# A change to a kernel

A Trainium2 kernel in raw Bass. Each change is traced through the code before it is run; then its result is given, and at the end why.

## The inputs

From the reference program:

~~~python
D_MODEL = 2048
BATCH = 1
SEQ = 256
DEPTH = 1
EPS = 1e-6
HEAD_DIM = 128
GLA_HEADS = 4
GLA_DK = 64
GLA_DV = 128
GLA_GATE_RANK = 16
GLA_TAU = 16.0
GLA_CHUNK = 64
DIL_HEADS = 12
DIL_PATTERNS = ((128, 1), (512, 4), (2048, 16))
ROPE_THETA = 500000.0
ROPE_DIM = HEAD_DIM // 4
MASK_VALUE = -1e30
PEER_HEADS = 8
PEER_NKEYS = 128
PEER_NEXPERTS = PEER_NKEYS * PEER_NKEYS
PEER_QDIM = 256
PEER_TOPK = 16
PEER_TOKEN_BLOCK = 128
GLA_QK_W = GLA_HEADS * GLA_DK
GLA_V_W = GLA_HEADS * GLA_DV
DIL_W = DIL_HEADS * HEAD_DIM
MIX_W = GLA_V_W + DIL_W
IN_SPLITS = (GLA_QK_W, GLA_QK_W, GLA_V_W, GLA_GATE_RANK, GLA_GATE_RANK, GLA_V_W, DIL_W, DIL_W, DIL_W)
IN_W = sum(IN_SPLITS)
DEPTH_2 = 2
EXPAND = 2
D_INNER = EXPAND * D_MODEL
PLE_DIM = 256
N_MIXERS = 2
POOL_WINDOWS = (2, 4, 8, 16)
N_POOL_GROUPS = len(POOL_WINDOWS)
POOL_GROUP_DIM = D_INNER // N_POOL_GROUPS
LRU_HEADS = 16
LRU_BLOCK = D_INNER // LRU_HEADS
CONV_WIDTH = 4
LRU_C = 8.0
RMS_EPS = 1e-6
def setup_inputs(seed=0):
    out = dict(first_inputs(seed))
    for name, value in second_inputs(seed + 1).items():
        if name != "x":
            out[name + "_2"] = value
    return out
def setup_inputs(seed=0):
    import zlib
    import numpy as np
    out = dict(_drawn_inputs(seed))
    spreads = {}
    factors = {'gla_bias_f': 3.072,
     'gla_bias_b': 2.828,
     'gla_out_g': 10.739,
     'q_norm_g': 6.163,
     'k_norm_g': 5.665,
     'conv_b_2': 3.192,
     'lru_ba_2': 61.381,
     'lru_bx_2': 36.427,
     'g_ple_in_2': 15.799,
     'norm2_g': 9.599,
     'g_post_2': 3.086,
     'pool_b_2': 3.018,
     'pool_scale_2': 4.132,
     'g_ple_out_2': 3.058}
    for name, (base, spread) in spreads.items():
        noise = np.random.default_rng([zlib.crc32(name.encode()), seed]).standard_normal(out[name].shape)
        drawn = base * np.exp(spread * noise) if base else spread * noise
        out[name] = jnp.asarray(drawn.astype(out[name].dtype))
    for name, factor in factors.items():
        out[name] = (out[name] * factor).astype(out[name].dtype)
    return out
~~~

## The kernel

This version passes the check below. Parts that the changes do not touch are left out, as marked.

~~~python
# ... lines 1 to 3 stand in the diff
FR = mybir.dt.float32r
U32 = mybir.dt.uint32
ALU = mybir.AluOpType
ACT = mybir.ActivationFunctionType
AX = mybir.AxisListType
T = 256
D = 2048
KD = 16
NRAW = 3
# ... lines 13 to 19 left out
VECS = [
    ("norm1_g", 16), ("norm2_g", 16), ("gla_bias", 4), ("gla_out_g", 4), ("q_norm_g", 1), ("k_norm_g", 1),
    ("g_pre_2", 32), ("g_post_2", 32), ("g_ple_in_2", 32), ("g_ple_out_2", 32),
    ("pool_b_2", 32), ("pool_scale_2", 32), ("conv_w_2", 128), ("conv_b_2", 32),
# ... lines 24 to 41 left out
C_L = [C_U1 + 56]
C_O = [C_L[0] + 80]
C_E = [C_O[0] + 32]
C_G = [C_E[0] + 2]
C_L.append(C_G[0] + 16)
C_O.append(C_L[1] + 72)
# ... lines 48 to 53 stand in the diff
    def __init__(self, sem, names):
        self.sem, self.names, self.k = sem, list(names), 0
        self.value = {n: i + 1 for i, n in enumerate(self.names)}
        assert len(self.value) == len(self.names)
    def one(self, name):
        assert self.names[self.k] == name, (name, self.names[self.k])
        self.k += 1
        return 1
    def at(self, name):
        return self.value[name]
def build(nc, d, out):
    place = {"at": 640}
    def put(name, shape, dt=F32):
        size = 4
        for x in shape[1:]:
            size *= x
        t = nc.alloc_sbuf_tensor_at(name, shape, dt, offset=place["at"])
        place["at"] += (size + 31) // 32 * 32
        assert place["at"] <= 229368, (name, place["at"])
        return t
    def sem(name):
        return nc.alloc_semaphore(name)
# ... lines 76 to 89 left out
    TMP = put("TMP", [128, 2, T])
    SP8 = put("SP8", [128, 3, 32])
    stream()
    base = place["at"]
# ... lines 94 to 105 left out
    QKV = put("QKV", [128, 3, 3, T])
# ... lines 107 to 136 left out
    ES = SP8[:, 0, 0:16]
    OA = put("OA", [128, 2, NB, 128])
    OB = put("OB", [128, 2, NB, 128])
    place["at"] = peer
    stream()
    CO = put("CO", [128, NC, 2, T], FR)
    place["at"] = base
    P = put("P", [128, 2, 2, T], FR)
    PT = put("PT", [128, 2, T])
    Y = put("Y", [128, 32, 2, T], FR)
    late = place["at"]
# ... lines 148 to 151 left out
    place["at"] = late
    UCS = put("UCS", [128, 2, 4, T])
    ZBS = put("ZBS", [128, 2, 4, T])
    RG = put("RG", [128, 4, T])
# ... lines 156 to 163 stand in the diff
    QY = GA[:, 40:56, :]
    SK = GA[:, 32:40, :].rearrange("p n t -> p (n t)").rearrange("p (c k) -> p c k", c=16)
    SC = GA[:, 56:72, :].rearrange("p n t -> p (n t)").rearrange("p (a c k) -> p a c k", a=2, c=16)
    BB, LS, E1, E2 = (XT[:, 4 * i:4 * i + 4, :] for i in range(4))
# ... lines 168 to 174 left out
    SM = TMP[:, :, :].rearrange("p s (a c) -> p s a c", a=2)
    SB = {0: SB0, 2: GA[:, 56:72, :], 4: OO, 6: EE, 8: OO}
    def vec(name, i=0, p0=0, p1=128):
        o = VOFF[name] + i
        return VEC[p0:p1, o:o + 1]
    order = []
    win = d["w_in"]
    for i in [8] + list(range(8)) + list(range(9, 13)):
        order.append(win[i])
    for h in range(12):
        for j in range(3):
            order.append(win[13 + 12 * j + h])
    order += [d["w_out"][i] for i in range(16)]
    order += [d["w_query"][i] for i in range(16)]
# ... lines 189 to 193 left out
    order += down_part(0) + up_part(0) + down_part(1) + up_part(1)
    w2 = d["w_in_2"]
    for g in range(4):
        order += [w2[8 * g + i] for i in range(8)]
        for hf in range(2):
            order += [w2[32 + 8 * g + 4 * hf + i] for i in range(4)]
            order += [d["pool_w"][4 * g + 2 * hf + i] for i in range(2)]
    for l in range(2):
        if l == 1:
            for g in range(8):
# ... lines 204 to 211 stand in the diff
    s_vec = sem("vec_landed")
    s_xt = [sem(f"xt_landed{i}") for i in range(4)]
    s_const = {n: sem(n + "_landed") for n in ("ones", "ident", "bias", "gmask", "rope", "rot", "scan", "gla_up",
                                              "iota", "sub_keys", "inv")}
# ... lines 216 to 224 left out
    s_used = sem("chunk_used")
    s_ah, s_al = sem("a_high_made"), sem("a_low_made")
    s_sq = sem("square_made")
# ... lines 228 to 234 left out
    s_zsig, s_zm = sem("z_sigmoid_made"), sem("z_multiplied")
    s_gsig, s_gm = sem("gate_sigmoid_made"), sem("gate_multiplied")
    s_om, s_eg, s_em = sem("o_scaled"), sem("e_times_gain"), sem("e_scaled")
    s_ev, s_eva = sem("evacuated_dve"), sem("evacuated_act")
    bank, need, EV, EVA = {}, {}, {}, {}
    held = {}
    def plan(key, b, by, value):
        bank[key], need[key] = b, held.get(b)
        held[b] = (by, value)
# ... lines 244 to 250 left out
    def plan_dve(key, b):
        nonlocal n_ev
        n_ev += 1
        EV[key] = n_ev
        plan(key, b, s_ev, n_ev)
    for c in range(C_GLA, C_WO):
        plan_dve(c, 5 if c == C_GLA + 3 else c % 3)
    for c in range(C_WO, C_D0):
        plan_dve(c, c % 4)
    for p in range(2):
        for c in range(C_DOWN[p], C_DOWN[p] + PARTS[p][1]):
            plan_dve(c, c % 4)
        for q in range(8):
            n_ev += 1
            EV["up", p, q] = n_ev
            plan(("up", p, q), up_bank(p, q), s_ev, n_ev)
    for l in range(2):
        k = 0
        for c in range(C_L[l], C_O[l]):
            x = (c - C_L[l]) % (9 if l else 20)
            if l == 0 and x in (12, 13, 18, 19):
                for o in range(2):
                    plan_dve((c, o), k % 4)
                    k += 1
# ... lines 275 to 289 stand in the diff
    a_free = {1: C_WO, 2: C_U1, 3: C_O[0], 4: C_L[1], 5: C_O[1]}
    PIECES = [(0, 2), (2, 4), (4, 8), (8, 12), (12, 16)]
    LAST_PIECES = [(0, 4), (4, 8), (8, 12), (12, 14), (14, 16)]
    def two(names):
# ... lines 294 to 296 left out
    ad_n = two(("nq", "nk", "r1", "r2", "r3", "sm", "mx", "rc", "m0", "m1", "hi", "lo"))
    AP = [Steps(sem(f"att_pe{w}"), ap_n[w]) for w in range(2)]
    AA = [Steps(sem(f"att_act{w}"), aa_n[w]) for w in range(2)]
    AD = [Steps(sem(f"att_dve{w}"), ad_n[w]) for w in range(2)]
    GP = Steps(sem("gla_pe"), ["up", "vt0", "vt1", "kt0", "kt1"] + [(x, k) for k in range(3) for x in ("sp", "st")]
               + [(x, h) for h in range(4) for x in ("sc0", "sc1", "o", "ss")])
    GS = Steps(sem("gla_act"), ["abs", "exp", "ln", "E1", "E2", "DC", "vn0", "vn1", "kn0", "kn1"]
               + [(x, h) for h in range(4) for x in ("er", "ot", "sq", "ln", "rs")])
    GL = Steps(sem("gla_dve"), ["z", "ls0", "ls", "scan", "bl", "rv", "bb", "ks"]
# ... lines 306 to 309 left out
    TP = Steps(sem("topk_pe"), [("sc", q, a) for q in range(4) for a in range(2)] + [("tr", a) for a in range(2)])
    TS = Steps(sem("topk_act"), [("sc", q, a) for q in range(4) for a in range(2)]
               + [x for a in range(2) for x in (("ex", a), ("ix", a, 0), ("ix", a, 1), ("ix", a, 2))])
    TD = Steps(sem("topk_dve"), [(s, a, hc) for q in range(4) for a in range(2) for hc in range(4 * q, 4 * q + 4)
# ... lines 314 to 339 left out
            coef_used[n_coef[p, i]] = C_UP[p] + i + 1
    L0 = Steps(sem("pool_dve"), ["up0"]
               + [x for g in range(4) for x in
                  [y for i in range(8) for y in [("s", g, i, k) for k in range(g + 1)]
# ... lines 344 to 355 stand in the diff
            e.dma_start(XT[:, 4 * i:4 * i + 4, :], x4[:, 4 * i:4 * i + 4, :]).then_inc(s_xt[i], 16)
        p2 = d["p_2"].rearrange("p (l k t) -> p l k t", l=2, k=2)
        piece(0)
        for c in range(NCH):
            if c >= NRAW:
                e.wait_ge(s_lo, c - NRAW + 1)
            e.dma_start(RAW[:, c % NRAW, :], order[c]).then_inc(s_raw[c % NRAW], 16)
# ... lines 363 to 399 left out
    def summed(e, m):
# ... lines 401 to 404 left out
        if m == 2:
            e.wait_ge(s_ev, EV["up", 1, 0])
# ... lines 407 to 433 left out
    def gla_pe(e, s):
        if s == 0:
            e.wait_ge(s_r, 2)
            e.wait_ge(s_ev, EV[C_GLA])
# ... lines 438 to 442 left out
        if s in (7, 8):
            src, nm = ((GV, "vt"), (KS, "kt"))[s - 7]
            if s == 7:
                e.wait_ge(s_const["ident"], 16)
                e.wait_ge(GL.sem, GL.at("z"))
                e.wait_ge(s_ev, EV[C_GLA + 8])
            else:
                e.wait_ge(GL.sem, GL.at(("ks", 3)))
            for hf in range(2):
                if s == 8:
                    e.wait_ge(GS.sem, GS.at(f"vn{hf}"))
# ... lines 454 to 457 left out
                ins.then_inc(GP.sem, GP.one(f"{nm}{hf}"))
# ... lines 459 to 543 left out
                e.wait_ge(AD[1 - w].sem, AD[1 - w].at(("lo", h - 1)))
# ... lines 545 to 585 left out
    def pe_out(e):
        n = 0
        for i in range(3):
            e.wait_ge(s_lo, C_WO + i + 1)
            wait_bank(e, C_WO + i)
            if i == 0:
                e.wait_ge(GS.sem, GS.at(("rs", 3)))
                e.wait_ge(GL.sem, GL.at(("lo", 3)))
            for k in range(12):
                if k >= 4 and i == 0:
                    e.wait_ge(AD[k % 2].sem, AD[k % 2].at(("lo", k - 4)))
# ... lines 597 to 612 left out
        for i in range(3):
            for k in range(12, 16):
                if i == 0:
                    e.wait_ge(AD[k % 2].sem, AD[k % 2].at(("lo", k - 4)))
# ... lines 617 to 630 left out
    def topk_pe(e, q, a):
        if q == 0 and a == 0:
            e.wait_ge(s_const["sub_keys"], 16)
        e.wait_ge(s_ev, EV[C_Q + 4 * q + 3])
# ... lines 635 to 641 left out
        ins.then_inc(TP.sem, TP.one(("sc", q, a)))
    def topk_index_pe(e, a):
        e.wait_ge(TD.sem, TD.at(("g2", a)))
        e.wait_ge(TS.sem, TS.at(("ix", 0, 2) if a else ("sc", 3, 1)))
# ... lines 646 to 690 left out
    def pe_pool(e):
        c0 = C_L[0]
        entering(e, 2, 2, c0)
        for g in range(4):
            for x in range(20):
                c = c0 + 20 * g + x
                if x in (12, 13, 18, 19):
                    e.wait_ge(L0.sem, L0.at(("lo", g, 7)))
# ... lines 699 to 706 left out
                        pass
    def wait_y(e, l, k):
        if l == 0:
            e.wait_ge(L0.sem, L0.at(("ly", k // 8, k % 8)))
# ... lines 711 to 729 stand in the diff
                e.wait_ge(s_lo, c + 1)
                for b in range(16):
                    ins = block(e, psum(("o", l, i)), c, b, Y, 16 * hf + b, hf == b == 0, hf == 1 and b == 15)
                ins.then_inc(s_used, 1)
# ... lines 734 to 749 left out
        c0, m = C_G[l], 5 + 4 * l
# ... lines 751 to 755 left out
    def pe_lru(e):
        c0 = C_L[1]
        entering(e, 6, 4, c0)
        for g in range(8):
            for x in range(9):
                c = c0 + 9 * g + x
                if x == 8:
# ... lines 763 to 765 left out
                    else:
                        e.wait_ge(RA.sem, RA.at(("ig", g - 1)))
                    for hh in range(2):
                        for ax in range(2):
                            for o in range(2):
                                for k in range(2):
                                    if ax == o == 0:
                                        e.wait_ge(L1.sem, L1.at(("lo", g, 2 * hh + k)))
# ... lines 774 to 780 left out
        e.wait_ge(RA.sem, RA.at(("ig", 6)))
# ... lines 782 to 795 left out
    def hi(e, c):
# ... lines 797 to 799 left out
        e.activation(WH[:, c % NSPL, :], RAW[:, c % NRAW, :], ACT.Copy).then_inc(s_hi, 1)
    def hi_to(e, c):
        while at_hi["n"] <= min(c, NCH - 1):
            hi(e, at_hi["n"])
            at_hi["n"] += 1
    def square(e, m, k, src):
# ... lines 806 to 811 left out
        e.activation(dst, src, ACT.Square).then_inc(s_sq, 1)
    def a_high(e, N, k, gain):
        if k == 0 and N:
            e.wait_ge(s_used, a_free[N])
        e.activation(A[:, k, 0, :], XT[:, k, :], ACT.Copy, scale=gain).then_inc(s_ah, 1)
    def norm(e, m):
# ... lines 818 to 823 left out
        e.activation(R[:, :], BANK[4][:, 0:T], ACT.Ln, bias=vec("eps"), scale=1.0 / D).then_inc(s_r, 1)
        e.wait_ge(s_r, 2 * m + 1)
        e.activation(R[:, :], R[:, :], ACT.Exp, scale=-0.5).then_inc(s_r, 1)
    def gla_act(e, s):
        if s == 1:
# ... lines 829 to 831 left out
            e.activation(E1[:, :, :], LS[:, :, :], ACT.Exp, scale=-1.0).then_inc(GS.sem, GS.one("exp"))
            e.wait_ge(GS.sem, GS.at("exp"))
            e.activation(E2[:, :, :], E1[:, :, :], ACT.Ln, bias=vec("one")).then_inc(GS.sem, GS.one("ln"))
        if s == 4:
            e.wait_ge(GL.sem, GL.at("bb"))
            e.activation(E1[:, :, :], BB[:, :, :], ACT.Exp).then_inc(GS.sem, GS.one("E1"))
            e.activation(E2[:, :, :], BB[:, :, :], ACT.Exp, scale=-1.0).then_inc(GS.sem, GS.one("E2"))
            e.activation(DC[:, :, :], BL[:, :, :], ACT.Exp).then_inc(GS.sem, GS.one("DC"))
        if s in (7, 8):
            dst, nm, pn = ((VN, "vn", "vt"), (KN, "kn", "kt"))[s - 7]
            for hf in range(2):
                e.wait_ge(GP.sem, GP.at(f"{pn}{hf}"))
                e.activation(dst[:, 2 * hf:2 * hf + 2, :, :],
                             BANK[3 + hf][:, :].rearrange("p (m s c) -> p m s c", m=2, s=2),
                             ACT.Copy).then_inc(GS.sem, GS.one(f"{nm}{hf}"))
        if 12 <= s < 28:
            h, w = (s - 12) // 4, (s - 12) % 4
            if w == 0:
                if h == 0:
                    e.wait_ge(GP.sem, GP.at("kt1"))
                e.activation(KS[:, h, :], GR[:, h, :], ACT.Exp, scale=-1.0).then_inc(GS.sem, GS.one(("er", h)))
            if w == 1:
                e.wait_ge(GP.sem, GP.at(("o", h)))
                e.activation(GV[:, h, :], BANK[4][:, 0:T], ACT.Copy).then_inc(GS.sem, GS.one(("ot", h)))
                e.activation(BB[:, h, :], BANK[4][:, 0:T], ACT.Square).then_inc(GS.sem, GS.one(("sq", h)))
# ... lines 857 to 863 left out
            e.wait_ge(GL.sem, GL.at(("lo", 3)))
# ... lines 865 to 883 left out
            e.wait_ge(AD[w].sem, AD[w].at(("mx", h)))
# ... lines 885 to 933 left out
    def act_out(e):
# ... lines 935 to 940 left out
        for n in range(16):
            hi_to(e, C_WO + n + (3 if n < 3 else 2))
            e.wait_ge(s_ev, EV[C_WO + n])
# ... lines 944 to 955 left out
    def topk_scores(e, q, a):
        e.wait_ge(TP.sem, TP.at(("sc", q, a)))
        e.activation(SC[:, a, 4 * q:4 * q + 4, :], BANK[5 + a][:, :].rearrange("p (c k) -> p c k", c=4),
                     ACT.Copy).then_inc(TS.sem, TS.one(("sc", q, a)))
    def gates_out(e, q):
# ... lines 961 to 966 left out
        e.activation(ST[:, s, :, w * NB:w * NB + NB].rearrange("p j t -> p t j"),
                     BANK[5 + q % 2][:, :].rearrange("p (t j) -> p t j", t=NB), ACT.Copy).then_inc(s_gev, 1)
# ... lines 969 to 973 left out
        s, before = r % 2, p0 + 8 * (r - 1)
# ... lines 975 to 980 left out
    def gelu(e, p, jj):
        c = C_DOWN[p] + jj
        e.wait_ge(s_ev, EV[c])
        if p == 0 and jj == 32:
            e.wait_ge(TP.sem, TP.at(("sc", 3, 1)))
# ... lines 986 to 989 left out
        e.activation(GA[:, jj, :], TMP[:, n_gelu[p, jj] % 2, :], ACT.Gelu_apprx_tanh).then_inc(s_gelu, 1)
    def down_act(e, p):
        for jj in range(PARTS[p][1]):
# ... lines 993 to 999 left out
            for a in range(2):
                if p == 0 and c == topk_end[a]:
                    e.wait_ge(TD.sem, TD.at(("g1", a)))
                    e.activation(IX[:, 2, :], IX[:, 2, :], ACT.Exp).then_inc(TS.sem, TS.one(("ex", a)))
                if p == 0 and c == topk_end[a] + 1:
                    e.wait_ge(TP.sem, TP.at(("tr", a)))
                    for x, dst in enumerate((I1T, I2T, GTT)):
                        e.activation(dst[:, a * 128:a * 128 + 128], BANK[7][:, x * 128:x * 128 + 128],
                                     ACT.Copy).then_inc(TS.sem, TS.one(("ix", a, x)))
# ... lines 1009 to 1017 left out
    def coef_hi(e, p, i):
# ... lines 1019 to 1022 left out
        e.activation(CO[:, (k - 1) % NC, 0, :], GA[:, i, :], ACT.Copy).then_inc(s_ch, 1)
# ... lines 1024 to 1039 left out
    def act_softplus(e):
        lam = VEC[:, VOFF["lru_L_2"]:VOFF["lru_L_2"] + 32]
        e.wait_ge(s_vec, 16)
        e.activation(SP8[:, 1, :], lam, ACT.Abs).then_inc(s_sp8[0], 1)
        e.wait_ge(s_sp8[0], 1)
        e.activation(SP8[:, 0, :], SP8[:, 1, :], ACT.Exp, scale=-1.0).then_inc(s_sp8[0], 1)
        e.wait_ge(s_sp8[1], 1)
        e.activation(SP8[:, 2, :], SP8[:, 1, :], ACT.Ln).then_inc(s_sp8[0], 1)
    def act_pool(e):
        c0 = C_L[0]
        for q in range(8):
            e.wait_ge(s_ev, EV["up", 1, q])
            for k in (2 * q, 2 * q + 1):
                a_high(e, 2, k, vec("g_pre_2", k))
            if q == 4:
                hi_to(e, c0 + 2)
        for k in range(KD):
            square(e, 2, k, XT[:, k, :])
        hi_to(e, c0 + 3)
        norm(e, 2)
        act_softplus(e)
        for g in range(4):
            for x in range(20):
                c = c0 + 20 * g + x
                if g or x > 1:
                    hi_to(e, c + 2)
                if x in (8, 9, 10, 11, 14, 15, 16, 17):
                    i = x - 8 if x < 12 else x - 10
                    e.wait_ge(s_ev, EV[c])
# ... lines 1069 to 1090 stand in the diff
        norm(e, m)
    def e_out(e, l, x):
        e.wait_ge(s_used, C_E[l] + x + 1)
        for q in range(4):
            e.activation(EE[:, 8 * x + 2 * q:8 * x + 2 * q + 2, :],
                         BANK[bank["e", l, x, q]][:, :].rearrange("p (a t) -> p a t", a=2), ACT.Copy).then_inc(s_eva, 1)
    def a_high_piece(e, N, done, k0, k1, gain):
        e.wait_ge(s_upd, done)
        for k in range(k0, k1):
            a_high(e, N, k, vec(gain[0], gain[1] + k))
    def act_ple(e, l):
        c0, N, gain = C_G[l], 3 + 2 * l, ("g_ple_in_2", 16 * l)
        hi_to(e, c0)
        a_high_piece(e, N, 10 * l + 1, 0, 2, gain)
        hi_to(e, c0 + 1)
# ... lines 1106 to 1112 left out
    def act_gate(e, l):
        c0, m = C_G[l], 5 + 4 * l
# ... lines 1115 to 1120 left out
        def sig(i):
            e.wait_ge(s_ev, EV[c0 + i])
            e.activation(TMP[:, i % 2, :], TMP[:, i % 2, :], ACT.Sigmoid).then_inc(s_gsig, 1)
# ... lines 1124 to 1126 left out
        def gain(i):
            e.wait_ge(s_sq, 16 * m + i + 1)
            e.activation(EE[:, i, :], EE[:, i, :], ACT.Copy, scale=vec("g_ple_out_2", 16 * l + i)).then_inc(s_eg, 1)
# ... lines 1130 to 1139 left out
        if l == 0:
            for x, (k0, k1) in enumerate(PIECES):
                if x == 1:
                    hi_to(e, c0 + 18)
                a_high_piece(e, 4, 5 + x + 1, k0, k1, ("g_pre_2", 16))
    def recur_act(e, g, x):
        if x == 0:
            e.wait_ge(s_used, C_L[1] + 9 * g + 9)
            if g:
                e.wait_ge(RD.sem, RD.at(("zy", g - 1)))
            for ax, dst, bn, nm in ((0, RG, "lru_ba_2", "rg"), (1, IG, "lru_bx_2", "ig")):
                for hh in range(2):
                    for o in range(2):
                        i = 2 * hh + o
# ... lines 1154 to 1174 stand in the diff
            if k == 10:
                hi_to(e, c0 + 3)
            square(e, 6, k, XT[:, k, :])
        norm(e, 6)
        for g in range(8):
            for x in range(9):
# ... lines 1181 to 1194 stand in the diff
        act_query(e)
        act_peer(e)
        act_pool(e)
        act_oproj(e, 0)
# ... lines 1199 to 1205 left out
    def lo(e, c):
        e.wait_ge(s_hi, c + 1)
        e.tensor_tensor(WL[:, c % NSPL, :], RAW[:, c % NRAW, :], WH[:, c % NSPL, :].bitcast(F32),
                        ALU.subtract).then_inc(s_lo, 1)
    def lo_to(e, c):
        while at_lo["n"] <= min(c, NCH - 1):
            lo(e, at_lo["n"])
            at_lo["n"] += 1
    def a_low(e, N, k, gain):
        e.wait_ge(s_ah, 16 * N + k + 1)
        e.scalar_tensor_tensor(A[:, k, 1, :], XT[:, k, :], gain, A[:, k, 0, :].bitcast(F32), ALU.mult,
                               ALU.subtract).then_inc(s_al, 1)
    def fold(e, m, i):
        S, w = SB[m], 4
        if i < 3:
            e.wait_ge(s_sq, 16 * m + 4 * i + 8)
# ... lines 1222 to 1226 left out
        e.tensor_tensor(S[:, 0:w, :], S[:, 0:w, :], rest, ALU.add).then_inc(s_acc, 1)
    def add_square(e, m, k):
        e.wait_ge(s_sq, 16 * m + k + 1)
        if k == 1:
            e.wait_ge(s_sum, m - 1)
            e.tensor_tensor(ACC[:, :], SQ[:, 0, :], SQ[:, 1, :], ALU.add).then_inc(s_acc, 1)
        elif k > 1:
            e.wait_ge(s_acc, acc0[m] + k - 1)
            e.tensor_tensor(ACC[:, :], ACC[:, :], SQ[:, k % 2, :], ALU.add).then_inc(s_acc, 1)
    def gla_dve(e, s):
        B4 = BB[:, :, :].rearrange("p n (c j) -> p n c j", c=4)
        if s == 0:
            e.wait_ge(GP.sem, GP.at("up"))
            e.wait_ge(s_sq, 16)
# ... lines 1241 to 1244 left out
        if s == 2:
            e.wait_ge(GS.sem, GS.at("ln"))
            e.scalar_tensor_tensor(BB[:, :, :], BB[:, :, :], 0.0, E2[:, :, :], ALU.min, ALU.subtract).then_inc(
# ... lines 1248 to 1296 left out
        if 12 <= s < 28:
            h, w = (s - 12) // 4, (s - 12) % 4
            if w == 0:
                e.wait_ge(s_const["gmask"], 16)
                for tb in range(2):
# ... lines 1302 to 1306 left out
                    e.tensor_tensor(SM[:, tb, 0, :], SM[:, tb, 0, :], SM[:, tb, 1, :], ALU.add).then_inc(
                        GL.sem, GL.one((f"ad{tb}", h)))
            if w == 1:
                e.wait_ge(GS.sem, GS.at(("er", h)))
                e.tensor_scalar(KS[:, h, :], KS[:, h, :], 1.0, None, ALU.add).then_inc(GL.sem, GL.one(("r1", h)))
# ... lines 1312 to 1315 left out
            if w == 3:
                ot = GV[:, h, :]
                e.wait_ge(GS.sem, GS.at(("rs", h)))
                e.scalar_tensor_tensor(ot, ot, vec("gla_out_g", h), BB[:, h, :], ALU.mult, ALU.mult).then_inc(
# ... lines 1320 to 1323 left out
                e.tensor_copy(M[:, h, 0, :], ot).then_inc(GL.sem, GL.one(("hi", h)))
                e.wait_ge(GL.sem, GL.at(("hi", h)))
                e.tensor_tensor(M[:, h, 1, :], ot, M[:, h, 0, :].bitcast(F32), ALU.subtract).then_inc(
                    GL.sem, GL.one(("lo", h)))
    def att_dve(e, x, h):
        w, s = h % 2, h % 3
        S, qk = AD[w], QKV[:, s, 0:2, :]
# ... lines 1331 to 1352 left out
            e.tensor_reduce(A5[:, w, 0], A1[:, w], AX.X, ALU.max, negate=True).then_inc(S.sem, S.one(("mx", h)))
# ... lines 1354 to 1362 left out
            e.tensor_copy(M[:, 4 + h, 0, :], BANK[7][:, 0:T]).then_inc(S.sem, S.one(("hi", h)))
            e.wait_ge(S.sem, S.at(("hi", h)))
            e.tensor_tensor(M[:, 4 + h, 1, :], BANK[7][:, 0:T], M[:, 4 + h, 0, :].bitcast(F32),
                            ALU.subtract).then_inc(S.sem, S.one(("lo", h)))
    def scaled(e, c, dst, m, p1=128):
        e.wait_ge(s_used, c + 1)
        e.wait_ge(s_r, 2 * m + 2)
        e.tensor_tensor(dst, psum(c)[0:p1], R[0:p1, :], ALU.mult).then_inc(s_ev, 1)
# ... lines 1371 to 1444 left out
                    e.wait_ge(TS.sem, TS.at(("sc", q, a)))
# ... lines 1446 to 1509 left out
            e.wait_ge(TS.sem, TS.at(("ex", a)))
# ... lines 1511 to 1556 left out
    def coef_lo(e, p, i):
        k = n_coef[p, i]
        e.wait_ge(s_ch, k)
        e.tensor_tensor(CO[:, (k - 1) % NC, 1, :], GA[:, i, :], CO[:, (k - 1) % NC, 0, :].bitcast(F32),
                        ALU.subtract).then_inc(s_cl, 1)
    def up_dve(e, p):
# ... lines 1563 to 1571 left out
        for q in range(8):
# ... lines 1573 to 1576 left out
            e.tensor_tensor(XT[:, 2 * q:2 * q + 2, :], XT[:, 2 * q:2 * q + 2, :],
                            BANK[up_bank(p, q)][:, :].rearrange("p (a t) -> p a t", a=2), ALU.add).then_inc(s_ev, 1)
# ... lines 1579 to 1586 left out
    def dve_softplus(e):
# ... lines 1588 to 1591 left out
        e.tensor_scalar(Y_, E_, 1.0, None, ALU.add).then_inc(s, 1)
        e.wait_ge(s_sp8[0], 3)
        e.scalar_tensor_tensor(E_, Y_, -1.0, E_, ALU.add, ALU.subtract).then_inc(s, 1)
# ... lines 1595 to 1599 left out
        e.tensor_tensor(M_, M_, E_, ALU.subtract).then_inc(s, 1)
        e.tensor_scalar(Y_, lam, -1.0, 0.0, ALU.mult, ALU.max).then_inc(s, 1)
        e.wait_ge(s, 6)
        e.tensor_tensor(Y_, Y_, M_, ALU.add).then_inc(s, 1)
# ... lines 1604 to 1607 left out
        c0 = C_L[0]
# ... lines 1609 to 1630 left out
    def pool_u(e, g, i, c):
# ... lines 1632 to 1634 left out
        e.wait_ge(s_ev, EV[c])
        src = 0
        for k in range(g + 1):
            dst, sh = 1 + k % 2, 1 << k
            e.tensor_tensor(UP[:, dst, 16:16 + T], UP[:, src, 16:16 + T], UP[:, src, 16 - sh:16 + T - sh],
                            ALU.add).then_inc(L0.sem, L0.one(("s", g, i, k)))
            e.wait_ge(L0.sem, L0.at(("s", g, i, k)))
            src = dst
        e.scalar_tensor_tensor(TMP[:, s, :], UP[:, src, 16:16 + T], 1.0 / w, UP[:, 0, 16:16 + T], ALU.mult,
                               ALU.subtract).then_inc(L0.sem, L0.one(("df", g, i)))
# ... lines 1645 to 1650 left out
        e.tensor_tensor(TMP[:, s, 0:16], UP[:, src, 16:32], UP[:, 0, 16:32], ALU.subtract).then_inc(
            L0.sem, L0.one(("fy", g, i)))
        e.wait_ge(L0.sem, L0.at(("fy", g, i)))
        e.tensor_copy(DD[:, i, 0, :], TMP[:, s, :]).then_inc(L0.sem, L0.one(("hi", g, i)))
        e.wait_ge(L0.sem, L0.at(("hi", g, i)))
        e.tensor_tensor(DD[:, i, 1, :], TMP[:, s, :], DD[:, i, 0, :].bitcast(F32), ALU.subtract).then_inc(
            L0.sem, L0.one(("lo", g, i)))
    def pool_y(e, g, i0, c):
        e.wait_ge(s_used, c + 1)
        for o in range(2):
            i = i0 + o
            n, s = 8 * g + i, i % 2
            e.tensor_scalar(TMP[:, s, :], psum((c, o)), vec("pool_b_2", n), vec("pool_scale_2", n), ALU.add,
                            ALU.mult).then_inc(s_ev, 1)
            e.wait_ge(s_ev, EV[c, o])
            e.wait_ge(s_silu, n + 1)
            e.tensor_tensor(TMP[:, s, :], TMP[:, s, :], ZS[:, i % 4, :], ALU.mult).then_inc(
                L0.sem, L0.one(("zm", g, i)))
            e.wait_ge(L0.sem, L0.at(("zm", g, i)))
            e.tensor_copy(Y[:, n, 0, :], TMP[:, s, :]).then_inc(L0.sem, L0.one(("hy", g, i)))
            e.wait_ge(L0.sem, L0.at(("hy", g, i)))
# ... lines 1672 to 1697 stand in the diff
            e.tensor_tensor(OO[:, k0:k1, :], OO[:, k0:k1, :], R[:, :].unsqueeze(1).broadcast_to([128, k1 - k0, T]),
                            ALU.mult).then_inc(s_om, 1)
            e.wait_ge(s_om, 5 * l + x + 1)
            e.tensor_tensor(XT[:, k0:k1, :], XT[:, k0:k1, :], OO[:, k0:k1, :], ALU.add).then_inc(s_upd, 1)
        def lows(x):
            for k in range(*PIECES[x]):
                a_low(e, 3 + 2 * l, k, vec("g_ple_in_2", 16 * l + k))
# ... lines 1705 to 1707 left out
        lo_to(e, C_G[l])
        lows(0)
        lo_to(e, C_G[l] + 1)
# ... lines 1711 to 1714 left out
        lo_to(e, C_G[l] + 2)
# ... lines 1716 to 1718 left out
    def dve_gate(e, l):
        c0, m = C_G[l], 5 + 4 * l
        def mul(i):
            e.wait_ge(s_gsig, 16 * l + i + 1)
            e.tensor_tensor(EE[:, i, :], EE[:, i, :], TMP[:, i % 2, :], ALU.mult).then_inc(s_gm, 1)
# ... lines 1724 to 1743 left out
        for x, (k0, k1) in enumerate(PIECES if l == 0 else LAST_PIECES):
# ... lines 1745 to 1747 left out
            e.tensor_tensor(XT[:, k0:k1, :], XT[:, k0:k1, :], EE[:, k0:k1, :], ALU.add).then_inc(s_upd, 1)
            if l == 0 and x:
                for k in range(*PIECES[x - 1]):
                    a_low(e, 4, k, vec("g_pre_2", 16 + k))
                if x == 2:
                    lo_to(e, c0 + 18)
        if l == 0:
            for k in range(*PIECES[4]):
                a_low(e, 4, k, vec("g_pre_2", 16 + k))
            fold(e, 6, 0)
            lo_to(e, c0 + 19)
            for i in range(1, 4):
                fold(e, 6, i)
    def recur_dve(e, g, x):
        S, UC, ZB = RD, UCS[:, g % 2], ZBS[:, g % 2]
# ... lines 1763 to 1834 stand in the diff
        topk = topk_dve(e)
        dve_query(e, topk)
        dve_peer(e, topk)
        dve_pool(e)
# ... lines 1839 to 1866 left out
def _layout(np, x):
# ... lines 1868 to 1914 left out
    bias = np.where(cnt > 0, np.log(np.maximum(cnt, 1.0)), -1e30).astype(f)
# ... lines 1916 to 1924 left out
    c2, s2 = np.concatenate([c, c], 0), np.concatenate([-s, s], 0)
# ... lines 1926 to 1947 left out
~~~

## The check

Each version is built for the chip and then run in the instruction-level simulator with its race detector on. The run must end, and the outputs must be finite and agree with the reference within bounds. A version can fail by a data race, a semaphore race, a deadlock, NaN or inf, wrong values, a read of memory that it has not written, or a refusal by the build. The simulator fills memory that was never written with NaN and refuses most reads of bytes that still belong to an earlier tile.

## Change 1, to the kernel above

~~~diff
--- before.py
+++ after.py
@@ -1,3 +1,4 @@
+import itertools
 import concourse.bass as bass
 from concourse import mybir
 F32 = mybir.dt.float32
@@ -48,6 +49,8 @@
 C_E.append(C_O[1] + 32)
 C_G.append(C_E[1] + 2)
 NCH = C_G[1] + 16
+LEAD = [4, 7]
+O_END = [[C_O[l] + (LEAD[l] + i if i < LEAD[l] else 2 * i + 1) for i in range(16)] for l in range(2)]
 C_DOWN = [C_D0, C_D1]
 C_UP = [C_U0, C_U1]
 class Steps:
@@ -156,8 +159,10 @@
     IG = put("IG", [128, 4, T])
     place["at"] = late
     OO = put("OO", [128, 16, T])
+    place["at"] = base + 4096 + 2048
+    YQ = put("YQ", [128, 32, 2, T])
     place["at"] = base
-    UQ = put("UQ", [128, 4 + T])
+    UQ = put("UQ", [128, 2, 4 + T])
     place["at"] = base + 4096 + 2048 + 49152
     EE = put("EE", [128, 16, T])
     BANK = [nc.alloc_psum_tensor(f"PS{i}", [128, 512], F32) for i in range(8)]
@@ -204,8 +209,8 @@
                 order += [w2[64 + 4 * g + i] for i in range(4)]
                 order += [w2[96 + 4 * g + i] for i in range(4)]
                 order += [d["lru_w"][g]]
-        order += [d["w_out_2"][32 * l + 2 * i + c] for c in range(2) for i in range(4)]
-        order += [d["w_out_2"][32 * l + i] for i in range(8, 32)]
+        order += [d["w_out_2"][32 * l + 2 * i + c] for c in range(2) for i in range(LEAD[l])]
+        order += [d["w_out_2"][32 * l + i] for i in range(2 * LEAD[l], 32)]
         order += [d["w_ple"][2 * l + i] for i in range(2)]
         order += [d["w_gate"][16 * l + i] for i in range(16)]
     assert len(order) == NCH, (len(order), NCH)
@@ -275,15 +280,16 @@
             elif l == 0 or x < 8:
                 plan_dve(c, k % 4)
                 k += 1
+        turn = itertools.cycle((0, 1, 2, 3, 5, 6, 7))
         for i in range(16):
-            plan(("o", l, i), i % 4, s_sq, 16 * (3 + 4 * l) + i + 1)
+            plan(("o", l, i), next(turn), s_sq, 16 * (3 + 4 * l) + i + 1)
         for x in range(2):
             for q in range(4):
                 n_eva += 1
                 EVA[l, x, q] = n_eva
-                plan(("e", l, x, q), (5, 6, 7, 0)[q] if x else q, s_eva, n_eva)
+                plan(("e", l, x, q), next(turn), s_eva, n_eva)
         for c in range(C_G[l], C_G[l] + 16):
-            plan_dve(c, c % 4)
+            plan_dve(c, next(turn))
     r_last = {1: (s_ev, EV[C_WO - 1]), 2: (s_ev, EV[C_D1 + 55]), 3: (s_ev, EV[C_L[0] + 77]),
               4: (s_om, 5), 5: (s_ev, EV[C_G[0] + 15]), 6: (s_em, 5), 7: (s_ev, EV[C_L[1] + 70]),
               8: (s_om, 10), 9: (s_ev, EV[C_G[1] + 15])}
@@ -344,12 +350,13 @@
                    + [(s, g, i) for s in ("df", "fx", "fy", "hi", "lo")]]
                   + [(s, g, i) for i in range(8) for s in ("zm", "hy", "ly")]])
     s_silu = sem("silu_made")
-    L1 = Steps(sem("lru_dve"), ["u0"] + [(s, g, i) for g in range(8) for i in range(4)
-                                         for s in ("c3", "c2", "c1", "c0", "hi", "lo")])
-    RD = Steps(sem("recur_dve"), [(x, g) for g in range(8) for x in
-                                  ("ui", "q0", "v0", "q1", "v1", "q2", "v2", "q3", "v3", "mx", "us", "sc", "zy",
-                                   "hi", "lo")])
-    RA = Steps(sem("recur_act"), [(x, g) for g in range(8) for x in ("rg", "ig", "th", "ex", "sr")])
+    RECUR_END = [(0,), (1,), (2, 3), (5, 6), (7,), (8,)]
+    L1 = Steps(sem("lru_dve"), ["u0"] + [(s, g, i) for g in range(8) for j in range(5)
+                                         for s, i in (("lo", j - 1), ("c2", j), ("c1", j), ("c0", j)) if 0 <= i < 4])
+    LA = Steps(sem("lru_act"), [(s, g, i) for g in range(8) for j in range(5)
+                                for s, i in (("c3", j), ("hi", j - 1)) if 0 <= i < 4])
+    RD = Steps(sem("recur_dve"), [(x, g) for g in range(8) for x in ("ui", "v", "us", "sc", "zy", "lo")])
+    RA = Steps(sem("recur_act"), [(x, g) for g in range(8) for x in ("rg", "ig", "th", "ex", "q", "mx", "sr", "hi")])
     def sp_program(e):
         x4 = d["xt"].rearrange("p (k t) -> p k t", k=KD)
         def piece(i):
@@ -711,19 +718,21 @@
         else:
             e.wait_ge(RD.sem, RD.at(("lo", k // 4)))
     def pe_oproj(e, l):
-        c0 = C_O[l]
+        c0, n = C_O[l], LEAD[l]
         for hf in range(2):
-            for i in range(4):
-                c = c0 + 4 * hf + i
+            for i in range(n):
+                c = c0 + n * hf + i
                 if hf == 0:
                     wait_bank(e, ("o", l, i))
+                    if l and i == 4:
+                        e.wait_ge(RA.sem, RA.at(("ig", 7)))
                 e.wait_ge(s_lo, c + 1)
                 for b in range(16):
                     if i == 0:
                         wait_y(e, l, 16 * hf + b)
                     ins = block(e, psum(("o", l, i)), c, b, Y, 16 * hf + b, hf == b == 0, hf == 1 and b == 15)
                 ins.then_inc(s_used, 1)
-        for i in range(4, 16):
+        for i in range(n, 16):
             wait_bank(e, ("o", l, i))
             for hf in range(2):
                 c = c0 + 2 * i + hf
@@ -1069,22 +1078,19 @@
                     e.activation(ZS[:, i % 4, :], ZS[:, i % 4, :], ACT.Silu).then_inc(s_silu, 1)
     def act_oproj(e, l):
         c0, m = C_O[l], 3 + 4 * l
-        if l == 1:
-            hi_to(e, c0 + 2)
-            recur_act(e, 7, 0)
-            recur_act(e, 7, 2)
-            hi_to(e, c0 + 3)
-            recur_act(e, 7, 6)
-        for i in range(4):
-            hi_to(e, c0 + i + 2)
-            if i == 2:
+        for j in range(LEAD[l]):
+            hi_to(e, c0 + j + 2)
+            if l == 1 and j < len(RECUR_END):
+                for x in RECUR_END[j]:
+                    recur_act(e, 7, x)
+            if j == 3:
                 e.wait_ge(s_pt[l], 16)
                 if l:
                     e.wait_ge(s_used, C_E[0] + 2)
                 e.activation(P[:, :, 0, :], PT[:, :, :], ACT.Copy).then_inc(s_ph, 1)
         for i in range(16):
-            for c in ((c0 + 4 + i,) if i < 4 else (c0 + 2 * i, c0 + 2 * i + 1)):
-                hi_to(e, c + 2)
+            c = O_END[l][i]
+            hi_to(e, c + 2)
             e.wait_ge(s_used, c + 1)
             e.activation(OO[:, i, :], psum(("o", l, i)), ACT.Copy, scale=vec("g_post_2", 16 * l + i))
             square(e, m, i, psum(("o", l, i)))
@@ -1154,21 +1160,28 @@
                         ins = e.activation(dst[:, i, :], BANK[4 + 2 * hh + ax][:, o * T:o * T + T], ACT.Sigmoid,
                                            bias=vec(bn, 4 * g + i))
                 ins.then_inc(RA.sem, RA.one((nm, g)))
-        if x == 2:
-            e.wait_ge(RD.sem, RD.at(("ui", g)))
+        if x == 1:
             e.wait_ge(s_sp8[1], 8)
             for i in range(4):
                 n = 4 * g + i
-                ins = e.activation(IG[:, i, :], RG[:, i, :], ACT.Tanh, scale=SP8[:, 1, n:n + 1])
+                ins = e.activation(YQ[:, n, 0, :], RG[:, i, :], ACT.Tanh, scale=SP8[:, 1, n:n + 1])
             ins.then_inc(RA.sem, RA.one(("th", g)))
-            e.wait_ge(RA.sem, RA.at(("th", g)))
             for i in range(4):
                 n = 4 * g + i
                 ins = e.activation(RG[:, i, :], RG[:, i, :], ACT.Exp, scale=SP8[:, 2, n:n + 1])
             ins.then_inc(RA.sem, RA.one(("ex", g)))
-        if x == 6:
-            e.wait_ge(RD.sem, RD.at(("mx", g)))
+        if x == 2:
+            e.wait_ge(RA.sem, RA.at(("ex", g)))
+            e.activation(YQ[:, 4 * g:4 * g + 4, 1, :], RG[:, :, :], ACT.Square).then_inc(
+                RA.sem, RA.one(("q", g)))
+        if x == 3:
+            e.wait_ge(RD.sem, RD.at(("v", g)))
+            e.activation(IG[:, :, :], IG[:, :, :], ACT.Relu).then_inc(RA.sem, RA.one(("mx", g)))
+            e.wait_ge(RA.sem, RA.at(("mx", g)))
             e.activation(IG[:, :, :], IG[:, :, :], ACT.Sqrt).then_inc(RA.sem, RA.one(("sr", g)))
+        if x == 7:
+            e.wait_ge(RD.sem, RD.at(("zy", g)))
+            e.activation(Y[:, 4 * g:4 * g + 4, 0, :], ZBS[:, g % 2], ACT.Copy).then_inc(RA.sem, RA.one(("hi", g)))
     def act_lru(e):
         c0 = C_L[1]
         for k in range(KD):
@@ -1181,14 +1194,24 @@
                 c = c0 + 9 * g + x
                 if g or x > 1:
                     hi_to(e, c + 2)
-                if g:
-                    recur_act(e, g - 1, x)
-                if 4 <= x < 8:
-                    i = x - 4
-                    e.wait_ge(s_ev, EV[c])
+                if 1 <= x < 5:
+                    n = 4 * g + x - 1
+                    e.wait_ge(s_ev, EV[c - 1])
+                    e.activation(UCS[:, g % 2, x - 1, :], UQ[:, n % 2, 4:4 + T], ACT.Identity,
+                                 bias=vec("conv_b_2", n), scale=vec("conv_w_2", 96 + n)).then_inc(
+                        LA.sem, LA.one(("c3", g, x - 1)))
+                if 5 <= x:
+                    i = x - 5
+                    e.wait_ge(s_ev, EV[c - 1])
                     if 4 * g + i >= 2:
                         e.wait_ge(s_zm, 4 * g + i - 1)
                     e.activation(TMP[:, i % 2, :], ZBS[:, g % 2, i, :], ACT.Sigmoid).then_inc(s_zsig, 1)
+                if 2 <= x < 6:
+                    e.wait_ge(L1.sem, L1.at(("c0", g, x - 2)))
+                    e.activation(Y[:, 4 * g + x - 2, 0, :], UCS[:, g % 2, x - 2, :], ACT.Copy).then_inc(
+                        LA.sem, LA.one(("hi", g, x - 2)))
+                if g:
+                    recur_act(e, g - 1, x)
     def act_program(e):
         act_first(e)
         act_out(e)
@@ -1672,26 +1695,21 @@
             e.tensor_tensor(Y[:, n, 1, :], TMP[:, s, :], Y[:, n, 0, :].bitcast(F32), ALU.subtract).then_inc(
                 L0.sem, L0.one(("ly", g, i)))
     def dve_oproj(e, l):
-        c0 = C_O[l]
+        c0, m = C_O[l], 3 + 4 * l
         if l == 1:
-            lo_to(e, c0 + 2)
-            recur_dve(e, 7, 1)
-            recur_dve(e, 7, 4)
-            recur_dve(e, 7, 5)
-            recur_dve(e, 7, 6)
-            lo_to(e, c0 + 3)
-            recur_dve(e, 7, 7)
-            recur_dve(e, 7, 8)
+            z_mult(e, 7, 3)
         for c in range(c0, C_E[l]):
-            if c0 + 6 < c < c0 + 10:
-                add_square(e, 3 + 4 * l, c - c0 - 6)
-            if c > c0 + 10 and (c - c0) % 2:
-                add_square(e, 3 + 4 * l, (c - c0 - 3) // 2)
+            for i in range(1, 16):
+                if O_END[l][i] + 2 == c:
+                    add_square(e, m, i)
             lo_to(e, c + 2)
+            if l == 1 and c - c0 < len(RECUR_END):
+                for x in RECUR_END[c - c0]:
+                    recur_dve(e, 7, x)
             if c == c0 + 3:
                 e.wait_ge(s_ph, l + 1)
                 e.tensor_tensor(P[:, :, 1, :], PT[:, :, :], P[:, :, 0, :].bitcast(F32), ALU.subtract).then_inc(s_pl, 1)
-        add_square(e, 3 + 4 * l, 15)
+        add_square(e, m, 15)
     def dve_ple(e, l):
         def update(x):
             k0, k1 = PIECES[x]
@@ -1763,72 +1781,69 @@
         if x == 1:
             e.wait_ge(RA.sem, RA.at(("ig", g)))
             e.tensor_tensor(UC, UC, IG[:, :, :], ALU.mult).then_inc(S.sem, S.one(("ui", g)))
-        if x in (4, 5):
-            e.wait_ge(RA.sem, RA.at(("ex", g)))
-            for i in (2 * (x - 4), 2 * (x - 4) + 1):
-                if i:
-                    e.wait_ge(S.sem, S.at((f"v{i - 1}", g)))
-                e.tensor_tensor(UQ[:, 4:4 + T], RG[:, i, :], RG[:, i, :], ALU.mult).then_inc(
-                    S.sem, S.one((f"q{i}", g)))
-                e.wait_ge(S.sem, S.at((f"q{i}", g)))
-                e.scalar_tensor_tensor(IG[:, i, :], UQ[:, 4:4 + T], 1.0, IG[:, i, :], ALU.add, ALU.mult).then_inc(
-                    S.sem, S.one((f"v{i}", g)))
-        if x == 6:
-            e.wait_ge(S.sem, S.at(("v3", g)))
-            e.tensor_scalar(IG[:, :, :], IG[:, :, :], 0.0, None, ALU.max).then_inc(S.sem, S.one(("mx", g)))
-        if x == 7:
+        if x == 3:
+            e.wait_ge(RA.sem, RA.at(("q", g)))
+            e.scalar_tensor_tensor(IG[:, :, :], YQ[:, 4 * g:4 * g + 4, 1, :], 1.0, YQ[:, 4 * g:4 * g + 4, 0, :],
+                                   ALU.add, ALU.mult).then_inc(S.sem, S.one(("v", g)))
+        if x == 5:
             e.wait_ge(RA.sem, RA.at(("sr", g)))
             e.tensor_tensor(UC, UC, IG[:, :, :], ALU.mult).then_inc(S.sem, S.one(("us", g)))
             e.wait_ge(S.sem, S.at(("us", g)))
-            for i in range(4):
+            for i in range(2):
+                e.tensor_tensor_scan(IG[:, i, :], RG[:, i, :], UC[:, i, :], 0.0, ALU.mult, ALU.add)
+        if x == 6:
+            for i in range(2, 4):
                 ins = e.tensor_tensor_scan(IG[:, i, :], RG[:, i, :], UC[:, i, :], 0.0, ALU.mult, ALU.add)
             ins.then_inc(S.sem, S.one(("sc", g)))
-        if x == 8:
-            n0 = 4 * g
             e.wait_ge(S.sem, S.at(("sc", g)))
             e.wait_ge(s_zm, 4 * g + 4)
             e.tensor_tensor(ZB, ZB, IG[:, :, :], ALU.mult).then_inc(S.sem, S.one(("zy", g)))
-            e.wait_ge(S.sem, S.at(("zy", g)))
-            e.tensor_copy(Y[:, n0:n0 + 4, 0, :], ZB).then_inc(S.sem, S.one(("hi", g)))
-            e.wait_ge(S.sem, S.at(("hi", g)))
-            e.tensor_tensor(Y[:, n0:n0 + 4, 1, :], ZB, Y[:, n0:n0 + 4, 0, :].bitcast(F32), ALU.subtract).then_inc(
-                S.sem, S.one(("lo", g)))
-    def lru_u(e, g, i, c):
-        UC, n = UCS[:, g % 2], 4 * g + i
-        scaled(e, c, UQ[:, 4:4 + T], 6)
-        e.wait_ge(s_ev, EV[c])
-        e.tensor_scalar(UC[:, i, :], UQ[:, 4:4 + T], vec("conv_w_2", 96 + n), vec("conv_b_2", n), ALU.mult,
-                        ALU.add).then_inc(L1.sem, L1.one(("c3", g, i)))
+        if x == 8:
+            e.wait_ge(RA.sem, RA.at(("hi", g)))
+            e.tensor_tensor(Y[:, 4 * g:4 * g + 4, 1, :], ZB, Y[:, 4 * g:4 * g + 4, 0, :].bitcast(F32),
+                            ALU.subtract).then_inc(S.sem, S.one(("lo", g)))
+    def lru_conv(e, g, i):
+        n = 4 * g + i
+        UC, U = UCS[:, g % 2, i, :], UQ[:, n % 2, :]
         for k in (2, 1, 0):
-            e.wait_ge(L1.sem, L1.at((f"c{k + 1}", g, i)))
-            e.scalar_tensor_tensor(UC[:, i, :], UQ[:, 1 + k:1 + k + T], vec("conv_w_2", 32 * k + n), UC[:, i, :],
-                                   ALU.mult, ALU.add).then_inc(L1.sem, L1.one((f"c{k}", g, i)))
-        e.wait_ge(L1.sem, L1.at(("c0", g, i)))
-        e.tensor_copy(Y[:, n, 0, :], UC[:, i, :]).then_inc(L1.sem, L1.one(("hi", g, i)))
-        e.wait_ge(L1.sem, L1.at(("hi", g, i)))
-        e.tensor_tensor(Y[:, n, 1, :], UC[:, i, :], Y[:, n, 0, :].bitcast(F32), ALU.subtract).then_inc(
+            if k == 2:
+                e.wait_ge(LA.sem, LA.at(("c3", g, i)))
+            else:
+                e.wait_ge(L1.sem, L1.at((f"c{k + 1}", g, i)))
+            e.scalar_tensor_tensor(UC, U[:, 1 + k:1 + k + T], vec("conv_w_2", 32 * k + n), UC, ALU.mult,
+                                   ALU.add).then_inc(L1.sem, L1.one((f"c{k}", g, i)))
+    def lru_low(e, g, i):
+        n = 4 * g + i
+        e.wait_ge(LA.sem, LA.at(("hi", g, i)))
+        e.tensor_tensor(Y[:, n, 1, :], UCS[:, g % 2, i, :], Y[:, n, 0, :].bitcast(F32), ALU.subtract).then_inc(
             L1.sem, L1.one(("lo", g, i)))
+    def z_mult(e, g, i):
+        e.wait_ge(s_zsig, 4 * g + i + 1)
+        ZB = ZBS[:, g % 2, i, :]
+        e.tensor_tensor(ZB, ZB, TMP[:, i % 2, :], ALU.mult).then_inc(s_zm, 1)
     def dve_lru(e):
         c0 = C_L[1]
-        e.memset(UQ[:, 0:4], 0.0).then_inc(L1.sem, L1.one("u0"))
+        e.memset(UQ[:, :, 0:4], 0.0).then_inc(L1.sem, L1.one("u0"))
         e.wait_ge(L1.sem, L1.at("u0"))
         for g in range(8):
-            ZB = ZBS[:, g % 2]
-            def z_mult(i):
-                e.wait_ge(s_zsig, 4 * g + i + 1)
-                e.tensor_tensor(ZB[:, i, :], ZB[:, i, :], TMP[:, i % 2, :], ALU.mult).then_inc(s_zm, 1)
             for x in range(9):
                 c = c0 + 9 * g + x
+                if 1 <= x < 5:
+                    scaled(e, c - 1, UQ[:, (4 * g + x - 1) % 2, 4:4 + T], 6)
+                if 5 <= x:
+                    scaled(e, c - 1, ZBS[:, g % 2, x - 5, :], 6)
+                if 2 <= x < 6:
+                    lru_low(e, g, x - 2)
+                if 6 <= x:
+                    z_mult(e, g, x - 6)
+                if g:
+                    if x == 0:
+                        z_mult(e, g - 1, 3)
+                    recur_dve(e, g - 1, x)
                 if g or x > 1:
                     lo_to(e, c + 2)
-                if g:
-                    recur_dve(e, g - 1, x)
-                if x < 4:
-                    lru_u(e, g, x, c)
-                if 4 <= x < 8:
-                    scaled(e, c, ZB[:, x - 4, :], 6)
-                if x > 4:
-                    z_mult(x - 5)
+                if 1 <= x < 5:
+                    lru_conv(e, g, x - 1)
     def dve_program(e):
         dve_first(e)
         dve_out(e)
~~~

### Trace

Step 1. The hunks in order.
- `itertools` is imported. `LEAD = [4, 7]` and `O_END` give the last chunk of each o output.
- `YQ` is an F32 view at `base+6144`, where `Y` lies. `UQ` becomes two rows of 260 floats.
- The `w_out_2` order follows `LEAD`.
- The o, e and gate outputs take banks from a turn over 0,1,2,3,5,6,7.
- `L1`, `RD` and `RA` get new step lists, and `LA` is new.
- `pe_oproj` leads with `n` outputs and adds a wait on `("ig", 7)`.
- `act_oproj` and `dve_oproj` spread the group 7 recurrence over `RECUR_END`.
- `recur_act` moves tanh to x == 1 into `YQ`, with Square, Relu and the y high part on ACT.
- `act_lru`, `recur_dve`, `lru_conv`, `lru_low`, `z_mult` and `dve_lru` are re-timed.

Step 2. Space. `P` is 4096 B, `PT` 2048 B and `Y` 65536 B, so `YQ` covers `Y` exactly. `UQ` takes 2080 B, inside `P`. `EE` starts at +49152 in `Y`, that is row 24. Nothing grows the total.

Step 3. Chunk order. For l=1 the lead chunks are c0..c0+6 (half 0) and c0+7..c0+13 (half 1), then i=7 at c0+14 and c0+15. `O_END[1]` gives 7, 8, .., 13, 15, .., 31. For l=0 it gives 4..7, 9, .., 31. The weight order uses `2*i+c` and then `2*LEAD[l]` upward, so it agrees.

Step 4. Banks. o0..o6 take 0,1,2,3,5,6,7, and o7 returns to bank 0 and needs `s_sq` of o0. ACT makes that square after `s_used` of c0+7 (l=1), before PE needs it at c0+14. e takes 2,3,5,6 and then 7,0,1,2. The last one reuses the bank of e(0,0), the same distance as before. Do o4..o6 of l=1 meet the lru gates in banks 5..7? `if l and i == 4: e.wait_ge(RA.sem, RA.at(("ig", 7)))` comes before them. At g=0, x=8, PE has already waited for `s_ev` values of lru chunks, later than every gate chunk of l=0.

Step 5. Step lists. DVE at x runs `lru_low(x-2)` then `lru_conv(x-1)`; `L1` with j=x-1 lists lo j-1, c2, c1, c0 of j. ACT at x runs c3 of x-1 and then hi of x-2, matching `LA`. `RD` runs ui(1), v(3), us(5), sc and zy(6), lo(8). `RA` runs rg, ig(0), th, ex(1), q(2), mx, sr(3), hi(7). All match.

Step 6. Deadlock. In a middle group, x=3, ACT gives c3(2) and hi(1), then waits v. DVE does scaled, lo(1) (needs hi(1)), then v. That progresses. DVE 5 needs sr (ACT 3), ACT 7 needs zy (DVE 6), DVE 8 needs hi (ACT 7). In the tail, ACT j=2 waits v at DVE c0+2, whose `lo_to(c0+4)` needs only the `hi_to` at the start of j=2. ACT j=4 waits zy from DVE c0+3. `add_square(1)` at c0+10 comes after `lo_to(c0+11)`, and ACT at i=2 has already made high c0+11. No cycle shows; the waits inside `hi` and `square` are left out.

Step 7. `UQ` reuse. `scaled` for n overwrites slot n%2, last read by convolution n-2 and by its ACT c3. At the previous x, `lru_low` for n-2 waited for `LA` hi, which waited for c0, and c0 followed c3. Closed by `e.wait_ge(LA.sem, LA.at(("hi", g, i)))`. ACT's later write of `P` at l=1 comes after its wait for c0 of (7,3).

Step 8. `Y` and `YQ`. tanh overwrites u high of group g after ACT waited `s_used` of its gate chunk at x == 0. The PE read of y waits for `RD` lo, which follows `RA` hi. The `OO` rows over `UCS` and `ZBS` are written after chunk c0+7 is used, and PE waited for lo(7) before finishing it.

Step 9. `z_mult`. (g,0..2) run at x=6..8 and (g,3) at x=0 of the next group, or at the head of `dve_oproj`. TMP reuse needs `s_zm >= 4g+i-1`; for i=1 it is 4g, made at x=0. Good.

Step 10. `RG` on ScalarE. At x == 0 ACT writes `RG[:, i, :]` by Sigmoid (four), incrementing rg, and then `IG` (four), incrementing ig. At x == 1 it reads `e.activation(YQ[:, n, 0, :], RG[:, i, :], ACT.Tanh, ...)`. What makes this read wait for the write? The only wait in that branch is `e.wait_ge(s_sp8[1], 8)`, a softplus value reached long before. The removed line `e.wait_ge(RD.sem, RD.at(("ui", g)))` did order it: ui waited for ig, which follows rg on `RA`.

Step 11. Is another wait in between enough? In group g+1 at x=1, ACT runs `hi_to` and then c3 after `s_ev` of chunk c-1. DVE increments that in `scaled`, issued before `recur_dve(e, g, 1)` with its ig wait. At x=0 DVE has no ig wait either. PE waits on ig(g) only at the next gate chunk. In the tail only `hi_to(c0+3)` lies between, and PE's ig(7) wait is at chunk c0+4. So no printed chain carries rg back to ACT. Four IG activations and some others do intervene.

Step 12. Does queue order suffice? The Trainium skill's Vector engine page says a same-engine read after write needs a semaphore, naming a ScalarE output read stale as the next op's scale. It also measured that one intervening DVE op removes the staleness, so real values may survive here. The kernel guards other such pairs: `s_r` between Ln and Exp, `("ex", g)` before Square, `("mx", g)` before Sqrt. The removed `("th", g)` wait also guarded Exp's overwrite of `RG`, which tanh reads; that pair is now unordered by any semaphore too.

Step 13. Other pair: DVE v overwrites `IG`, which ui reads, and waits only for q. In the tail only issue order holds it. The reverse path is sound: us waits sr, which follows v, and `RD` at v covers ui.

Step 14. Operands. Identity with [128,1] bias and scale, Relu, Square and a strided F32 output are ordinary ACT forms. The arithmetic is unchanged: sqrt(max((1+a²)·tanh, 0)).

Step 15. Weighing. Counts, banks and values hold together. The fault found is the tanh read of `RG` with no wait on `("rg", g)` or `("ig", g)`, first met for group 0 during group 1, on every schedule. The forecast is a data race there; the doubt is whether the intervening ScalarE instructions count as order.

Verdict before the run: it fails with a data race (chance of passing: 30 in 100).

### Result

The version failed with a data race.

~~~text
RaceCondition: Single-core race (core 0)
READ(RG_112) without proper synchronization with prior op WRITE(RG_112) which is Activation instruction #1269, but this READ is only synchronized with Activation instructions through #1268.
Prior Instruction I-35313 : ACT Activation wait:S[chunk_used]>=476 out=[dt.float32@RG_112_set:[[1024, 128], [1, 256]]] in=[dt.float32@PS4_set:[[512, 128], [1, 256]], dt.float32@VEC_54_set+394:[[492, 128], [1, 1]], 1, 0] func=ActivationFunctionType.Sigmoid 
Current Instruction I-35327 : ACT Activation wait:S[sp8_dve]>=8 out=[dt.float32@YQ_115_set:[[16384, 128], [1, 256]]] in=[dt.float32@RG_112_set:[[1024, 128], [1, 256]], 0, dt.float32@SP8_60_set+32:[[96, 128], [1, 1]], 0] func=ActivationFunctionType.Tanh 
~~~

## Trying a fix

Steps 10 to 12 found it: the named Tanh into YQ_115 waits only for sp8_dve, while Activation #1269, the Sigmoid of `RG[:, 0, :]`, is counted only by "rg". The dropped "th" wait and step 13's missing "ui" wait are mended alongside.

~~~diff
--- before.py
+++ after.py
@@ -1162,4 +1162,5 @@
                 ins.then_inc(RA.sem, RA.one((nm, g)))
         if x == 1:
+            e.wait_ge(RA.sem, RA.at(("rg", g)))
             e.wait_ge(s_sp8[1], 8)
             for i in range(4):
@@ -1167,4 +1168,5 @@
                 ins = e.activation(YQ[:, n, 0, :], RG[:, i, :], ACT.Tanh, scale=SP8[:, 1, n:n + 1])
             ins.then_inc(RA.sem, RA.one(("th", g)))
+            e.wait_ge(RA.sem, RA.at(("th", g)))
             for i in range(4):
                 n = 4 * g + i
@@ -1784,4 +1786,5 @@
         if x == 3:
             e.wait_ge(RA.sem, RA.at(("q", g)))
+            e.wait_ge(S.sem, S.at(("ui", g)))
             e.scalar_tensor_tensor(IG[:, :, :], YQ[:, 4 * g:4 * g + 4, 1, :], 1.0, YQ[:, 4 * g:4 * g + 4, 0, :],
                                    ALU.add, ALU.mult).then_inc(S.sem, S.one(("v", g)))
~~~

The "rg" increment rides on the last of the four Sigmoids, so its count covers every `RG` row that Tanh reads. The "th" wait orders Exp behind Tanh, and the "ui" wait orders v behind the read of `IG`. All three wait for increments issued earlier on the same engine, so no cycle or new count arises. The remaining risk is a second race in the re-timed `YQ`, `UQ` or bank code, or one resting on left-out lines. Chance of passing: 80 in 100.

The patched version passed the check.

The pass confirms that the patch cures the race; the patched version was not run on a chip. "counted only by "rg"" is false: `RA.one((nm, g))` also increments for "ig", after the same Sigmoid. Neither the "th" nor the "ui" wait is proven necessary by this pass. The "th" wait restores one that the change removed; the re-timed recurrence stays whole.

## Why change 1 failed

The deciding rule, from the message, is that issue order on ScalarE alone does not order a read after a write. Before the change, `e.wait_ge(RD.sem, RD.at(("ui", g)))` protected the Tanh, because `ui` waits for `("ig", g)`, which follows `rg` on ScalarE. The activations between leave harm on a chip unclear: the Trainium skill's Vector engine page measured one intervening op as a remedy on DVE.

The trace in hindsight. Step 10 decided it, with the exact write, read and lost wait, and step 11 found no chain carrying `rg` back. Step 15 placed it rightly in group 0.

The result settles the doubt of steps 11 and 12: the intervening activations do not count as order for the checker. Step 7's "At the previous x" is false for i = 0 and 1, where `lru_low` for n-2 ran in the group before; its order still holds. Step 6 partly rested on left-out waits in `hi` and `square`; the patched version ran to its end.

To carry over. When a re-timed recurrence drops a cross-engine wait, list every earlier read and write it ordered transitively, including those of the waiting engine itself, and find a remaining chain of semaphore waits for each later access that conflicts with one of them.
